# A change to a kernel

A Trainium2 kernel in raw Bass. Each change is traced through the code before it is run; then its result is given, and at the end why.

## The inputs

From the reference program:

~~~python
D_MODEL = 1024
BATCH = 1
SEQ = 2048
DEPTH = 1
CHUNK = 64
SSD_EXPAND = 2
SSD_INNER = SSD_EXPAND * D_MODEL
SSD_HEADDIM = 64
SSD_HEADS = SSD_INNER // SSD_HEADDIM
SSD_GROUPS = 4
SSD_STATE = 128
SSD_CONV = 4
SSD_CONV_DIM = SSD_INNER + 2 * SSD_GROUPS * SSD_STATE
DT_MIN = 0.001
DT_MAX = 0.1
SC_WIDTH = D_MODEL
SC_CONV = 3
N_BRANCHES = 2
_S0 = SSD_INNER
_S1 = _S0 + SSD_CONV_DIM
_S2 = _S1 + SSD_HEADS
_S3 = _S2 + SC_WIDTH
_S4 = _S3 + SC_WIDTH
_S5 = _S4 + SC_WIDTH
IN_DIM = _S5 + N_BRANCHES * D_MODEL
IN_SPLITS = (_S0, _S1, _S2, _S3, _S4, _S5)
N_EXPERTS = 32
TOP_K = 4
EXPERT_FF = D_MODEL
SWIGLU_LIMIT = 7.0
SWIGLU_ALPHA = 1.702
DN_ALPHA = (2.0 * DEPTH) ** 0.25
DN_BETA = (8.0 * DEPTH) ** -0.25
LN_EPS = 1e-5
RMS_EPS = 1e-5
N_ADA = 6
kernel_name = 'hybrid_ssd_shortconv_moe_deepnorm'
_drawn_inputs = setup_inputs
def setup_inputs(seed: int = 0) -> dict:
    key = jax.random.key(seed)
    ks = jax.random.split(key, 26)
    L, D = DEPTH, D_MODEL
    def nrm(k, shape, scale):
        return jax.random.normal(k, shape, jnp.float32) * scale
    dt0 = jnp.exp(jax.random.uniform(ks[7], (L, SSD_HEADS), jnp.float32,
                                     minval=math.log(DT_MIN), maxval=math.log(DT_MAX)))
    return {
        'x': nrm(ks[0], (BATCH, SEQ, D), 1.0),
        'c': nrm(ks[1], (BATCH, D), 1.0),
        'w_ada': nrm(ks[2], (L, D, N_ADA * D), D ** -0.5),
        'b_ada': nrm(ks[3], (L, N_ADA * D), 0.02),
        'w_in': nrm(ks[4], (L, D, IN_DIM), D ** -0.5),
        'conv_ssd_w': nrm(ks[5], (L, SSD_CONV, SSD_CONV_DIM), SSD_CONV ** -0.5),
        'conv_ssd_b': nrm(ks[6], (L, SSD_CONV_DIM), 0.02),
        'dt_bias': dt0 + jnp.log(-jnp.expm1(-dt0)),
        'a_log': jnp.log(jax.random.uniform(ks[8], (L, SSD_HEADS), jnp.float32, minval=1.0, maxval=16.0)),
        'd_skip': 1.0 + nrm(ks[9], (L, SSD_HEADS), 0.02),
        'ssd_norm_w': 1.0 + nrm(ks[10], (L, SSD_INNER), 0.02),
        'w_ssd_out': nrm(ks[11], (L, SSD_INNER, D), DN_BETA * SSD_INNER ** -0.5),
        'conv_short_w': nrm(ks[12], (L, SC_CONV, SC_WIDTH), SC_CONV ** -0.5),
        'w_short_out': nrm(ks[13], (L, SC_WIDTH, D), DN_BETA * SC_WIDTH ** -0.5),
        'b_gate': nrm(ks[14], (L, N_BRANCHES * D), 0.02),
        'w_o': nrm(ks[15], (L, D, D), DN_BETA * D ** -0.5),
        'ln1_g': 1.0 + nrm(ks[16], (L, D), 0.02),
        'ln1_b': nrm(ks[17], (L, D), 0.02),
        'w_router': nrm(ks[18], (L, D, N_EXPERTS), D ** -0.5),
        'b_router': nrm(ks[19], (L, N_EXPERTS), 0.01),
        'w_gu': nrm(ks[20], (L, N_EXPERTS, D, 2 * EXPERT_FF), D ** -0.5),
        'b_gu': nrm(ks[21], (L, N_EXPERTS, 2 * EXPERT_FF), 0.02),
        'w_down': nrm(ks[22], (L, N_EXPERTS, EXPERT_FF, D), DN_BETA * EXPERT_FF ** -0.5),
        'b_down': nrm(ks[23], (L, N_EXPERTS, D), 0.02),
        'ln2_g': 1.0 + nrm(ks[24], (L, D), 0.02),
        'ln2_b': nrm(ks[25], (L, D), 0.02),
    }
def setup_inputs(seed=0):
    import zlib
    import numpy as np
    out = dict(_drawn_inputs(seed))
    spreads = {}
    factors = {'conv_ssd_b': 8.0,
     'd_skip': 25.625,
     'ssd_norm_w': 24.592,
     'b_gate': 8.0,
     'b_router': 4.356,
     'b_gu': 8.0,
     'b_down': 8.0,
     'ln2_g': 8.285,
     'ln2_b': 8.033}
    for name, (base, spread) in spreads.items():
        noise = np.random.default_rng([zlib.crc32(name.encode()), seed]).standard_normal(out[name].shape)
        drawn = base * np.exp(spread * noise) if base else spread * noise
        out[name] = __import__('jax').numpy.asarray(drawn.astype(out[name].dtype))
    for name, factor in factors.items():
        out[name] = (out[name] * factor).astype(out[name].dtype)
    return out
~~~

## The kernel

This version passes the check below. Parts that the changes do not touch are left out, as marked.

~~~python
import math
from contextlib import ExitStack
import concourse.bass as bass
from concourse import mybir
F32 = mybir.dt.float32
F32R = mybir.dt.float32r
I32 = mybir.dt.int32
U32 = mybir.dt.uint32
ALU = mybir.AluOpType
ACT = mybir.ActivationFunctionType
AX = mybir.AxisListType
P = 128
D = 1024
SEQ = 2048
KD = D // P
TT = SEQ // P
INNER = 2 * D
HEADS = 32
HD = 64
GROUPS = 4
HG = HEADS // GROUPS
# ... lines 22 to 24 left out
EXPERTS = 32
TOPK = 4
FF = D
# ... lines 28 to 32 left out
BANK = 512
# ... lines 34 to 39 left out
ROW_XBC = 0
ROW_Z = ROW_XBC + N_XBC
ROW_Q = ROW_Z + N_Z
ROW_GATE = ROW_Q + N_SC
# ... lines 44 to 49 left out
SH1, SC1 = 0, KD
ADA_G1, ADA_SH2, ADA_SC2, ADA_G2 = range(4)
ADA_FIRST = 2 * D // BANK
class Shared:
    pass
def wait(eng, sem, value):
    if isinstance(value, int) and value <= 0:
        return
    eng.wait_ge(sem, value)
def apart(eng, S):
    eng.sem_inc(S.passed, 1)
def pipeline(eng, n, unroll, stages):
# ... lines 62 to 65 left out
    def one(r):
# ... lines 67 to 82 left out
class Chain:
    def __init__(self, eng, sem):
        self.eng, self.sem, self.n, self.k = eng, sem, 0, 0
# ... lines 86 to 88 left out
        self.k += 1
        ins.then_inc(self.sem, 1)
        self.eng.wait_ge(self.sem, self.n + self.k)
    def end(self):
        assert self.k == self.per, (self.k, self.per)
def stack(ctx, nc, phase):
    def sb(name, shape, dt=F32):
        return ctx.enter_context(nc.sbuf_tensor(f"{phase}_{name}", shape, dt))
    def ps(name, shape, dt=F32):
        return ctx.enter_context(nc.psum_tensor(f"{phase}_ps_{name}", shape, dt))
    return sb, ps
def product(pe, out, lhs, rhs, steps):
    parts = ((0, 0), (0, 1), (1, 0))
    for k in range(steps):
# ... lines 103 to 129 stand in the diff
                pool.memset(S.eps[:], EPS).then_inc(consts, 1)
                pool.wait_ge(consts, 2)
                pool.affine_select(out=S.tri[:], in_=S.ones[:], pattern=[[1, P]], compare_op=ALU.is_ge, fill=0.0,
                                   base=0, channel_multiplier=-1).then_inc(consts, 1)
# ... lines 134 to 280 stand in the diff
                        last = act.activation(ht[half][:, k, :], psT[half][:, k, :], ACT.Identity,
# ... lines 282 to 295 stand in the diff
        W = TT * HEADS
        w = sb("w", [P, KD, HEADS])
        w_hi = sb("w_hi", [P, KD, HEADS], F32R)
        w_lo = sb("w_lo", [P, KD, HEADS], F32R)
        bias = sb("bias", [P, HEADS])
        alog = sb("alog", [P, HEADS])
        a = sb("a", [P, HEADS])
        v = sb("v", [P, W])
        av = sb("av", [P, W])
        e = sb("e", [P, W])
        u = sb("u", [P, W])
        um = sb("um", [P, W])
        zero = sb("zero", [P, W])
        ln = sb("ln", [P, W])
        la = sb("la", [P, W])
        acT = sb("acT", [HEADS, SEQ])
        psD = ps("dt", [P, W])
        psA = ps("acum", [P, W])
        psE = ps("total", [P, W])
        psAT = ps("acumT", [HEADS, SEQ])
        loads, w_rounded, w_split, dt_done, link, exp_a, exp_v, ln_u, la_ready, sums, turned, copied, stored, tail = (
# ... lines 317 to 322 left out
        with nc.Block() as block:
            @block.sync
            def _(sp):
                sp.dma_start(w[:], A["w_dt"].rearrange("p (k n) -> p k n", k=KD)).then_inc(loads, 16)
                sp.dma_start(bias[:], A["dt_bias"][0].partition_broadcast(P)).then_inc(loads, 16)
                sp.dma_start(alog[:], A["a_log"][0].partition_broadcast(P)).then_inc(loads, 16)
                sp.wait_ge(copied, 1)
                apart(sp, S)
                sp.dma_start(S.acum_d, acT[:]).then_inc(stored, 16)
                sp.wait_ge(stored, 16)
            @block.tensor
            def _(pe):
                pe.wait_ge(w_split, 1)
                for b in range(SEQ // BANK):
                    product(pe, psAT[:, b * BANK:(b + 1) * BANK], [lambda k, x=x: x[:, k, :] for x in (w_hi, w_lo)],
                            [lambda k, x=x: x[:, k, b * BANK:(b + 1) * BANK] for x in (h_hi, h_lo)], KD).then_inc(heads_done, 1)
# ... lines 339 to 344 left out
                pe.matmul(psE[:], S.ones[:], la[:], start=True, stop=True).then_inc(sums, 1)
# ... lines 346 to 348 left out
                last.then_inc(turned, 1)
            @block.scalar
            def _(act):
                act.wait_ge(loads, 48)
                act.copy(w_hi[:], w[:]).then_inc(w_rounded, 1)
                act.activation(a[:], alog[:], ACT.Exp).then_inc(exp_a, 1)
                for b in range(SEQ // BANK):
                    act.wait_ge(heads_done, b + 1)
                    act.copy(acT[:, b * BANK:(b + 1) * BANK], psAT[:, b * BANK:(b + 1) * BANK]).then_inc(heads_kept, 1)
# ... lines 358 to 365 left out
                act.wait_ge(turned, 1)
                act.copy(acT[:], psAT[:]).then_inc(copied, 1)
                act.wait_ge(tail, 2)
            @block.vector
            def _(dve):
                dve.wait_ge(w_rounded, 1)
                dve.tensor_tensor(w_lo[:], w[:], w_hi[:].bitcast(F32), ALU.subtract).then_inc(w_split, 1)
# ... lines 373 to 397 left out
def project(nc, A, S, sem, sems, h_hi, h_lo):
    with ExitStack() as ctx:
        sb, _ = stack(ctx, nc, "prj")
# ... lines 401 to 405 left out
        w_in, params, w_rounded, w_split, done = sem("prj_w"), sem("prj_params"), sem("prj_w_rounded"), sem("prj_w_split"), sem("prj_done")
        def load_w(sp, n):
            wait(sp, w_split, n)
            apart(sp, S)
            sp.dma_start(w[:], A["w_in_t"][bass.ds(n * P, P), :].rearrange("p (k m) -> p k m", k=KD)).then_inc(w_in, 16)
# ... lines 411 to 420 left out
def whole_tiles(nc, A, S, sem, sems, h_hi, h_lo, w_hi, w_lo, gb, params, w_split, done, load_w, round_w, split_w):
    with ExitStack() as ctx:
        sb, ps = stack(ctx, nc, "prj")
# ... lines 424 to 439 left out
        sums, high, middle, low = (t[0:HEADS, :] for t in (c_sb, cx, ob[0], ob[1]))
# ... lines 441 to 453 left out
        with nc.Block() as block:
            @block.sync
            def _(sp):
# ... lines 457 to 466 left out
                def load(q, s):
                    if not (isinstance(q, int) and 2 * q + s < 2):
                        load_w(sp, 2 * q + s)
# ... lines 470 to 472 left out
            def _(pe):
                def tile(q, s):
                    n = 2 * q + s
                    pe.wait_ge(w_split, n + 1)
                    wait(pe, drained, n - 1)
                    for b in range(TB):
                        last = product(pe, psP[s][:, b * BANK:(b + 1) * BANK],
                                       [lambda k, x=x: x[:, k, :] for x in (w_hi[s], w_lo[s])],
                                       [lambda k, x=x: x[:, k, b * BANK:(b + 1) * BANK] for x in (h_hi, h_lo)], KD)
                    last.then_inc(done, 1)
                pipeline(pe, N_WHOLE, 2, [(0, tile)])
# ... lines 484 to 583 left out
def scan_tiles(nc, A, S, sem, sems, h_hi, h_lo, w_hi, w_lo, gb, w_split, done, load_w, round_w, split_w):
    with ExitStack() as ctx:
        sb, ps = stack(ctx, nc, "ssd")
        GT = HG * HD // P
# ... lines 588 to 590 left out
        STEPS = 3 * KD
        PER = BANKS * STEPS // UNITS
        HALF = PER // 2
# ... lines 594 to 601 left out
        bT, cT = ring("bT", 2, [P, P]), ring("cT", 2, [P, P])
# ... lines 603 to 642 left out
        def bank_rows(B):
            n = B // TB
            row = ROW_Q + n // 3 if is_q(B) else ROW_GATE + n // 3 * 2 + n % 3
# ... lines 646 to 650 left out
        with nc.Block() as block:
            @block.sync
            def _(sp):
                def load_x(u):
                    g, c = place(u)
                    s, cols = u % 2, slice(c * P, (c + 1) * P)
                    wait(sp, turned, u - 1)
                    wait(sp, cs_ready, later(u - 2) if u > 1 else 0)
                    wait(sp, xs_ready, u - 1)
                    apart(sp, S)
                    for dst, row in ((bT[s], ROW_XBC + N_Z + g), (cT[s], ROW_XBC + N_Z + GROUPS + g)):
                        sp.dma_start(dst[:], S.rows_d[row * P:(row + 1) * P, cols]).then_inc(xb_in[s], 16)
                    row = ROW_XBC + g * GT
                    sp.dma_start(xT[s][:], S.rows_d[row * P:(row + GT) * P, cols].rearrange("(a p) t -> p a t", p=P)).then_inc(xb_in[s], 16)
# ... lines 665 to 669 left out
                def load_z(u):
# ... lines 671 to 673 left out
                    row = ROW_Z + g * GT
# ... lines 675 to 698 left out
            def _(pe):
                def bank_step(i):
                    B, k, part = i // STEPS, i % STEPS // 3, i % 3
# ... lines 702 to 723 left out
                def front(u):
                    s = u % 2
                    pe.wait_ge(xb_in[s], 48 * (u // 2 + 1))
                    wait(pe, x_ready, u)
                    wait(pe, b_ready, u)
                    wait(pe, masked, u)
                    for a in range(GT):
                        pe.transpose(psX[:, a * P:(a + 1) * P], xT[s][:, a, :], S.ident[:])
                    pe.transpose(psB[:, 0:P], bT[s][:], S.ident[:])
                    pe.matmul(psB[:, P:2 * P], bT[s][:], cT[s][:], start=True, stop=True).then_inc(turned, 1)
                def back(u):
# ... lines 735 to 741 left out
                    for h in range(HG):
                        rows, cols = slice(h % 2 * HD, (h % 2 + 1) * HD), slice(h // 2 * P, (h // 2 + 1) * P)
# ... lines 744 to 770 left out
            def _(act):
                def decays(u):
                    s, (g, c) = u % 2, place(u)
                    wait(act, y_done, u - 1)
                    for h in range(HG):
                        if h % HH == 0:
                            act.wait_ge(acum_done, 2 * u + h // HH + 1)
                        col = c * HEADS + g * HG + h
# ... lines 779 to 841 left out
                def front(u):
                    s = u % 2
                    dve.wait_ge(turned, u + 1)
                    wait(dve, y_done, u - 1)
                    dve.tensor_tensor(xd[s][:], psX[:].rearrange("p (h d) -> p h d", h=HG),
                                      heads(S.dt, u).unsqueeze(2).to_broadcast([P, HG, HD]), ALU.mult).then_inc(x_ready, 1)
                    dve.wait_ge(b_ready, u + 1)
                    wait(dve, m_ready, u)
                    dve.tensor_tensor(cbm[:], psB[:, P:2 * P], S.tri[:], ALU.mult).then_inc(masked, 1)
# ... lines 851 to 917 left out
def branches(nc, A, S, sem, sems):
    with ExitStack() as ctx:
        sb, ps = stack(ctx, nc, "brn")
# ... lines 921 to 924 left out
        NRAW, NSQ = 8, 4
# ... lines 926 to 932 left out
        HALF = ITEMS // 2
# ... lines 934 to 943 left out
        raw_in, w_in, gates_in = sems("brn_raw", NRAW), sems("brn_w", 2), sems("brn_gates", 2)
# ... lines 945 to 960 left out
                def load_w(u, n, s, tb):
                    for c in range(2):
                        wait(sp, w_split, 2 * u - 1 + c)
                        apart(sp, S)
                        sp.dma_start(w[c][:], A["w_branch_t"][bass.ds(n * P, P), c * HALF * P:(c + 1) * HALF * P]
                                     .rearrange("p (k m) -> p k m", k=HALF)).then_inc(w_in[c], 16)
# ... lines 967 to 971 left out
                def load(u, n, s, tb):
                    load_w(u, n, s, tb)
                    load_gates(u, n, s, tb)
# ... lines 975 to 1132 left out
        sb, ps = stack(ctx, nc, "mix")
# ... lines 1134 to 1145 left out
        xt, r, x1, xn = pair("x", [P, D]), pair("r", [P, D]), pair("x1", [P, D]), pair("xn", [P, D])
        st, mv, sd, rs = pair("st", [P, 2, 6]), pair("mv", [P, 2]), pair("sd", [P, 1]), pair("rs", [P, 1])
# ... lines 1148 to 1150 left out
        psT = ps("t", [P, KD, P])
# ... lines 1152 to 1171 left out
                def load(q, s):
                    t = 2 * q + s
                    wait(sp, summed, t - 1)
                    apart(sp, S)
                    sp.dma_start(mt[s][:], S.mixin_d[:, bass.ds(t * P, P)].rearrange("(k p) t -> p k t", p=P)).then_inc(t_in[s], 16)
                    sp.dma_start(xt[s][:], A["x"][bass.ds(t * P, P), :]).then_inc(t_in[s], 16)
                    if isinstance(q, int) and t == 0:
                        params()
# ... lines 1180 to 1241 left out
                def turn(q, s):
                    t = 2 * q + s
                    pe.wait_ge(h_ready, t + 1)
                    wait(pe, h_kept, t)
                    for k in range(KD):
                        last = pe.transpose(psT[:, k, :], xn[s][:, k * P:(k + 1) * P], S.ident[:])
                    last.then_inc(turned, 1)
# ... lines 1249 to 1313 left out
def route(nc, A, S, sem, sems):
    with ExitStack() as ctx:
        sb, ps = stack(ctx, nc, "rt")
        E = EXPERTS
# ... lines 1318 to 1352 left out
        psR = ps("rank", [P, TT * E])
        psC = ps("count", [P, TT * E])
# ... lines 1355 to 1360 left out
            def _(pool):
                pool.iota(iota_e[:], [[1, E]], base=0, channel_multiplier=0, allow_small_or_imprecise_dtypes=True).then_inc(iotas, 1)
                pool.iota(iota_t[:], [[1, MOE_COLS]], base=0, channel_multiplier=0, allow_small_or_imprecise_dtypes=True).then_inc(iotas, 1)
                pool.iota(iota_p[:], [[1, P]], base=0, channel_multiplier=0, allow_small_or_imprecise_dtypes=True).then_inc(iotas, 1)
                pool.iota(token[:], [[P, TT]], base=1, channel_multiplier=1, allow_small_or_imprecise_dtypes=True).then_inc(iotas, 1)
                pool.iota(spare[:], [[1, 1]], base=SEQ, channel_multiplier=1, allow_small_or_imprecise_dtypes=True).then_inc(iotas, 1)
                pool.affine_select(out=strict[:], in_=S.ones[:], pattern=[[1, P]], compare_op=ALU.is_gt, fill=0.0,
                                   base=0, channel_multiplier=-1).then_inc(iotas, 1)
# ... lines 1369 to 1382 left out
            def _(act):
                act.wait_ge(diffs, 1)
                act.activation(S.probs[:], S.probs[:], ACT.Exp).then_inc(exped, 1)
                for j in range(TT * TOPK):
                    act.wait_ge(token_picks, j + 1)
                    act.activation(pick_col[:, j, 1, :], pick_col[:, j, 0, :], ACT.Identity, scale=ratio[:, j:j + 1]).then_inc(prob_picks, 1)
# ... lines 1389 to 1464 left out
def experts(nc, A, S, sem, sems):
    with ExitStack() as ctx:
        sb, ps = stack(ctx, nc, "moe")
# ... lines 1468 to 1476 left out
        b_gu = sb("b_gu", [P, F2])
# ... lines 1478 to 1482 left out
        rows = sb("rows", [P, D])
# ... lines 1484 to 1486 left out
        psT = ps("t", [P, KD, P])
        home_i = sb("home_i", [P, 1], I32)
        x_in, stored, homed = sem("moe_x"), sem("moe_stored"), sem("moe_homed")
        gu_in, dn_in = sems("moe_gu_in", GL), sems("moe_dn_in", DL)
        bgu_in, picked, gu_hi, gu_lo, dn_hi, dn_lo, gu_used, dn_used, h_turned, \
            h_hi, h_lo, g_added, u_added, u_cut, gated, sig_done, act_ready, a_turned, a_hi, a_lo, rows_kept = (
# ... lines 1493 to 1511 left out
        with nc.Block() as block:
# ... lines 1513 to 1586 left out
            def _(act):
# ... lines 1588 to 1612 left out
                def keep_rows(i):
                    act.wait_ge(dn_used, DN * (i + 1))
                    wait(act, stored, 16 * i)
                    act.activation(rows[:], psD[:], ACT.Identity, scale=S.slot_prob[:, bass.ds(i, 1)]).then_inc(rows_kept, 1)
# ... lines 1617 to 1707 left out
def combine(nc, A, S, sem, sems, out):
    with ExitStack() as ctx:
        sb, ps = stack(ctx, nc, "fin")
# ... lines 1711 to 1714 left out
        st, mv, sd, rs, nb = ring("st", [P, 2, 6]), ring("mv", [P, 2]), ring("sd", [P, 1]), ring("rs", [P, 1]), ring("nb", [P, 1])
# ... lines 1716 to 1724 left out
        psT = ps("dense", [E3, SEQ])
        psB = [ps(f"rest{i}", [P, D]) for i in range(2)]
        par_in, bdn_in, bdn_gated, copied, bdn_high, bdn_ready, turned, dense_high, dense_ready, rested, gated, added, halves, stats, root, inverse, shifted, normed, scaled, ready = (
# ... lines 1728 to 1730 left out
        with nc.Block() as block:
            @block.gpsimd
            def _(pool):
                def offset(q, s):
                    t = SLOT * q + s
                    pool.wait_ge(scaled, t + 1)
                    pool.tensor_tensor(yo[s][:], yo[s][:], lb[:], ALU.add).then_inc(ready, 1)
                pool.wait_ge(par_in, 48)
                pipeline(pool, TT, SLOT, [(3, offset)])
            @block.sync
            def _(sp):
                def load(q, s):
                    t = SLOT * q + s
                    wait(sp, scaled, t - SLOT + 1)
                    apart(sp, S)
                    sp.dma_start(x1[s][:], S.x1_d[bass.ds(t * P, P), :]).then_inc(x1_in[s], 16)
                    sp.dma_start(acc[s][:], S.sum_d[bass.ds(t * P, P), :]).then_inc(acc_in[s], 16)
# ... lines 1748 to 1765 left out
            def _(pe):
# ... lines 1767 to 1773 left out
                def rest(t):
# ... lines 1775 to 1777 left out
                    for c in range(D // BANK):
                        cols = slice(c * BANK, (c + 1) * BANK)
# ... lines 1780 to 1785 left out
            def _(act):
                def take_root(q, s):
                    act.wait_ge(stats, SLOT * q + s + 1)
                    act.activation(sd[s][:], mv[s][:, 1:2], ACT.Sqrt, bias=S.eps[:]).then_inc(root, 1)
                def normalise(q, s):
                    t = SLOT * q + s
                    act.wait_ge(shifted, t + 1)
                    act.activation(acc[s][:], acc[s][:], ACT.Identity, bias=nb[s][:], scale=rs[s][:]).then_inc(normed, 1)
                act.wait_ge(turned, 1)
                act.copy(d_high[:], psT[:]).then_inc(dense_high, 1)
                act.wait_ge(bdn_gated, 2)
                act.copy(b_high[:], b_dn[:]).then_inc(bdn_high, 1)
                act.wait_ge(dense_high, 1)
                act.copy(d_part[0:2 * EXPERTS, :], d_high[0:2 * EXPERTS, :].bitcast(F32)).then_inc(dense_ready, 1)
                act.wait_ge(bdn_high, 1)
                act.copy(b_part[0:EXPERTS, :], b_high[0:EXPERTS, :].bitcast(F32)).then_inc(bdn_ready, 1)
                act.copy(b_part[2 * EXPERTS:E3, :], b_high[2 * EXPERTS:E3, :].bitcast(F32)).then_inc(bdn_ready, 1)
                pipeline(act, TT, SLOT, [(1, take_root), (1, normalise)])
            @block.vector
            def _(dve):
                for i in range(3):
                    dve.tensor_copy(dense3[:, :, i, :], S.dense[:].rearrange("p (t e) -> p t e", e=EXPERTS)).then_inc(copied, 1)
                dve.tensor_scalar(alpha[:], S.ident[:], DN_ALPHA, None, ALU.mult).then_inc(bdn_gated, 1)
# ... lines 1809 to 1811 left out
                low, mid = slice(2 * EXPERTS, E3), slice(EXPERTS, 2 * EXPERTS)
                dve.wait_ge(dense_high, 1)
                dve.tensor_tensor(d_part[low, :], psT[low, :], d_high[low, :].bitcast(F32), ALU.subtract).then_inc(dense_ready, 1)
                dve.wait_ge(bdn_high, 1)
                dve.wait_ge(bdn_gated, 2)
                dve.tensor_tensor(b_part[mid, :], b_dn[mid, :], b_high[mid, :].bitcast(F32), ALU.subtract).then_inc(bdn_ready, 1)
                def blend(q, s):
# ... lines 1819 to 1825 left out
                    for half in range(2):
                        dve.bn_stats(st[s][:, half, :], acc[s][:, half * BANK:(half + 1) * BANK]).then_inc(halves, 1)
                    dve.wait_ge(halves, 2 * (t + 1))
                    apart(dve, S)
                    dve.bn_aggr(mv[s][:], st[s][:]).then_inc(stats, 1)
                def invert(q, s):
                    t = SLOT * q + s
                    dve.wait_ge(root, t + 1)
                    dve.reciprocal(rs[s][:], sd[s][:]).then_inc(inverse, 1)
                    dve.wait_ge(inverse, t + 1)
                    dve.scalar_tensor_tensor(out=nb[s][:], in0=mv[s][:, 0:1], scalar=-1.0, in1=rs[s][:], op0=ALU.mult,
                                             op1=ALU.mult).then_inc(shifted, 1)
                def scale(q, s):
                    t = SLOT * q + s
                    dve.wait_ge(normed, t + 1)
# ... lines 1841 to 1843 left out
def build(nc, A, out):
    with ExitStack() as top:
        in_use = []
        def sem(name):
            in_use.append(nc.alloc_semaphore(name=name))
            return in_use[-1]
# ... lines 1850 to 1853 left out
        def sems(name, n):
            return [sem(f"{name}{i}") for i in range(n)]
        def dram(name, shape, dt=F32):
            return nc.dram_tensor(name, shape, dt).ap()
        S = Shared()
        S.passed = nc.alloc_semaphore(name="passed")
        S.ada_d = dram("ada_scratch", (1, 4 * D))
        S.rows_d = dram("rows_scratch", (N_ROWS * P, SEQ))
        S.acum_d = dram("acum_scratch", (HEADS, SEQ))
        S.parts_d = dram("parts_scratch", (3 * HEADS, SEQ))
        S.y_d = dram("y_scratch", (INNER, SEQ))
        S.mixin_d = dram("mixin_scratch", (D, SEQ))
        S.x1_d = dram("x1_scratch", (SEQ, D))
        S.h2_d = dram("h2_scratch", (SEQ, D))
        S.b_gu_d = dram("b_gu_scratch", (EXPERTS, 2 * FF))
        S.sum_d = dram("sum_scratch", (SEQ + P, D))
        sb, _ = stack(top, nc, "keep")
        S.ident = sb("ident", [P, P])
        S.tri = sb("tri", [P, P])
        S.ones = sb("ones", [P, P])
        S.eps = sb("eps", [P, 1])
        with ExitStack() as ctx:
# ... lines 1876 to 1882 stand in the diff
            S.chunk_decay = sb("chunk_decay", [P, TT * HEADS])
            with ExitStack() as hctx:
# ... lines 1885 to 1891 stand in the diff
        sb, _ = stack(top, nc, "keep")
        S.probs = sb("probs", [P, TT * TOPK])
        S.logits = sb("logits", [P, TT * EXPERTS])
        S.dense = S.logits
        S.slot_token = sb("slot_token", [P, MOE_COLS], I32)
        S.slot_home = sb("slot_home", [P, MOE_COLS], I32)
        S.slot_prob = sb("slot_prob", [P, MOE_COLS])
        S.expert = sb("expert", [P, MOE_COLS], I32)
        S.fresh = sb("fresh", [P, MOE_COLS], I32)
        S.tiles = sb("tiles", [P, 1], I32)
        branches(nc, A, S, sem, sems)
        mix_out(nc, A, S, sem, sems)
        route(nc, A, S, sem, sems)
        experts(nc, A, S, sem, sems)
        combine(nc, A, S, sem, sems, out)
        in_use.append(S.passed)
        release_semaphores()
def layouts(i):
# ... lines 1910 to 1913 left out
    w_in = i["w_in"][0]
    short = w_in[:, s2:s2 + 3 * D].reshape(D, 3, N_SC, P)
    gates = w_in[:, s2 + 3 * D:].reshape(D, N_SC, 2, P)
    late = np.concatenate([gates, short[:, 0].reshape(D, N_SC, 1, P)], axis=2)
    w_main = np.concatenate([w_in[:, z1:s1], w_in[:, 0:z1], short[:, 1:3].transpose(0, 2, 1, 3).reshape(D, 2 * D),
                             late.reshape(D, 3 * D)], axis=1)
    def col_tiles(w, width=P):
        rows, n = w.shape
        return w.reshape(rows // P, P, n // width, width).transpose(2, 1, 0, 3).reshape(n // width * P, rows // P * width)
    def expert_rows(w, rows):
        e, k, n = w.shape
        return w.reshape(e, rows // P, k // rows, P, n).transpose(0, 1, 3, 2, 4).reshape(e * rows, k // rows * n)
    def columns(v):
        return v.reshape(-1, P).T
# ... lines 1928 to 1934 stand in the diff
        "conv_w": i["conv_ssd_w"][0].reshape(CONV, N_XBC, P).transpose(2, 1, 0).reshape(P, N_XBC * CONV),
        "conv_b": columns(i["conv_ssd_b"][0]),
        "short_w": i["conv_short_w"][0].reshape(SCONV, N_SC, P).transpose(2, 1, 0).reshape(P, N_SC * SCONV),
        "b_gateT": columns(i["b_gate"][0]),
        "dt_bias": i["dt_bias"],
        "a_log": i["a_log"],
        "d_skipT": columns(np.repeat(i["d_skip"][0], HD)),
        "ssd_norm_wT": columns(i["ssd_norm_w"][0]),
        "w_branch_t": col_tiles(np.concatenate([i["w_ssd_out"][0], i["w_short_out"][0]], axis=0)),
        "w_o": i["w_o"][0],
        "ln1_g": i["ln1_g"], "ln1_b": i["ln1_b"],
        "w_router_t": col_tiles(i["w_router"][0], EXPERTS),
        "b_router": i["b_router"],
        "w_gu_t": expert_rows(i["w_gu"][0], GU_ROWS),
        "b_gu": i["b_gu"][0],
# ... lines 1950 to 1958 left out
    arrays, A = {}, {}
# ... lines 1960 to 1962 left out
        A[name] = nc.dram_tensor(f"in_{name}", a.shape, mybir.dt.from_np(a.dtype), kind="ExternalInput").ap()
# ... lines 1964 to 1967 left out
~~~

## The check

Each version is built for the chip and then run in the instruction-level simulator with its race detector on. The run must end, and the outputs must be finite and agree with the reference within bounds. A version can fail by a data race, a semaphore race, a deadlock, NaN or inf, wrong values, a read of memory that it has not written, or a refusal by the build. The simulator fills memory that was never written with NaN and refuses most reads of bytes that still belong to an earlier tile.

## Change 1, to the kernel above

~~~diff
--- before.py
+++ after.py
@@ -103,27 +103,63 @@
         for n, (a, b) in enumerate(parts):
             last = pe.matmul(out, lhs[a](k), rhs[b](k), start=(k == 0 and n == 0), stop=(k == steps - 1 and n == 2))
     return last
-def modulation(nc, A, S, sem, sems):
+def front(nc, A, S, sem, sems, h_hi, h_lo):
     with ExitStack() as ctx:
-        sb, ps = stack(ctx, nc, "mod")
+        sb, ps = stack(ctx, nc, "nin")
+        R = 4
+        GROUP = 4
+        W = GROUP * BANK
+        NG = 6 * D // W
+        NWA = 4
+        STRIP = P // GROUP
+        assert (NG - 1) * KD == TT and W == 2 * D
         cT = sb("cT", [P, KD])
-        rows = sb("rows", [1, ADA_FIRST * BANK])
-        wa = [sb(f"w{b}", [P, KD, BANK]) for b in range(ADA_FIRST)]
-        b_gu = sb("b_gu", [EXPERTS, 2 * FF])
-        psR = [ps(f"row{b}", [P, BANK]) for b in range(ADA_FIRST)]
-        psT = ps("cols", [P, BANK])
-        small_in, consts, silu_done, row_done, row_added, turned, table = (
-            sem(f"mod_{n}") for n in ("small_in", "consts", "silu", "row", "row_added", "turned", "table"))
-        bgu_in, bgu_plus, bgu_out = sem("mod_bgu_in"), sem("mod_bgu_plus"), sem("mod_bgu_out")
-        w_in = sems("mod_w", ADA_FIRST)
+        b_col = sb("b_col", [P, 2 * KD])
+        xt = [sb(f"x{i}", [P, D]) for i in range(R)]
+        st = [sb(f"st{i}", [P, 2, 6]) for i in range(R)]
+        mv = [sb(f"mv{i}", [P, 2]) for i in range(R)]
+        sd = [sb(f"sd{i}", [P, 1]) for i in range(R)]
+        rs = [sb(f"rs{i}", [P, 1]) for i in range(R)]
+        ht = [sb(f"h{i}", [P, KD, P]) for i in range(2)]
+        wa = [sb(f"w{i}", [P, W]) for i in range(NWA)]
+        kept = [sb(f"kept{g}", [P, BANK]) for g in range(2)]
+        bias = [sb(f"bias{g}", [P, BANK]) for g in range(1, NG)]
+        b_up = sb("b_up", [EXPERTS, FF])
+        psT = [ps(f"t{i}", [P, KD, P]) for i in range(2)]
+        psR = [ps(f"row{i}", [P, BANK]) for i in range(NG)]
+        psC = ps("cols", [P, 2 * KD])
+        x_in, w_in = sems("nin_x", R), sems("nin_w", NWA)
+        small_in, col_in, consts, silu_done, chunk_done, first_kept, turned, biased, table, bias_in, row_kept, row_added, plus_one, row_out = (
+            sem(f"nin_{n}") for n in ("small", "col", "consts", "silu", "chunk", "first_kept", "turned", "biased", "table", "bias",
+                                      "row_kept", "row_added", "plus_one", "row_out"))
+        bgu_in, bgu_plus, bgu_out = sem("nin_bgu_in"), sem("nin_bgu_plus"), sem("nin_bgu_out")
+        halves, stats, sqrt_done, inverse, normed, transposed, modulated, rounded, split = (
+            sem(f"nin_{n}") for n in ("halves", "stats", "sqrt", "inverse", "normed", "transposed", "modulated", "rounded", "split"))
+        def strip(t, j):
+            return t[j * STRIP:j * STRIP + 1, :]
         with nc.Block() as block:
             @block.sync
             def _(sp):
+                def load_w(i):
+                    g, k = i // KD, i % KD
+                    wait(sp, chunk_done, i - NWA + 1)
+                    apart(sp, S)
+                    sp.dma_start(wa[i % NWA][:], A["w_ada"][k * P:(k + 1) * P, g * W:(g + 1) * W]).then_inc(w_in[i % NWA], 16)
+                def load_x(t):
+                    wait(sp, transposed, t - R + 1)
+                    apart(sp, S)
+                    sp.dma_start(xt[t % R][:], A["x"][t * P:(t + 1) * P, :]).then_inc(x_in[t % R], 16)
                 sp.dma_start(cT[:], A["cT"]).then_inc(small_in, 16)
-                sp.dma_start(rows[:], A["b_ada"][0:1, 0:ADA_FIRST * BANK]).then_inc(small_in, 16)
-                for b in range(ADA_FIRST):
-                    sp.dma_start(wa[b][:], A["w_ada_t"][b].rearrange("p (k n) -> p k n", k=KD)).then_inc(w_in[b], 16)
-                sp.dma_start(b_gu[:], A["b_gu"]).then_inc(bgu_in, 16)
+                for i in range(KD):
+                    load_w(i)
+                    if i == NWA - 1:
+                        sp.dma_start(b_col[:], A["b_adaT"]).then_inc(col_in, 16)
+                for t in range(R):
+                    load_x(t)
+                for t in range(TT):
+                    load_w(KD + t)
+                    if t + R < TT:
+                        load_x(t + R)
             @block.gpsimd
             def _(pool):
                 pool.memset(S.ones[:], 1.0).then_inc(consts, 1)
@@ -134,147 +170,72 @@
                 pool.affine_select(out=S.ident[:], in_=S.ones[:], pattern=[[1, P]], compare_op=ALU.is_equal, fill=0.0,
                                    base=0, channel_multiplier=-1).then_inc(consts, 1)
                 pool.wait_ge(consts, 4)
+                pool.wait_ge(chunk_done, KD)
+                pool.dma_start(b_up[:], A["b_gu"][:, FF:2 * FF]).then_inc(bgu_in, 16)
+                for g in range(1, NG):
+                    for j in range(GROUP):
+                        b = g * GROUP + j
+                        pool.dma_start(strip(bias[g - 1], j), A["b_ada"][0:1, b * BANK:(b + 1) * BANK]).then_inc(bias_in, 16)
+                pool.dma_start(S.b_gu_d[:, 0:FF], A["b_gu"][:, 0:FF]).then_inc(bgu_out, 16)
                 pool.wait_ge(bgu_in, 16)
-                pool.tensor_scalar(b_gu[:, FF:2 * FF], b_gu[:, FF:2 * FF], 1.0, None, ALU.add).then_inc(bgu_plus, 1)
+                pool.tensor_scalar(b_up[:], b_up[:], 1.0, None, ALU.add).then_inc(bgu_plus, 1)
                 pool.wait_ge(bgu_plus, 1)
                 apart(pool, S)
-                pool.dma_start(S.b_gu_d, b_gu[:]).then_inc(bgu_out, 16)
-                pool.wait_ge(bgu_out, 16)
-            @block.scalar
-            def _(act):
-                act.wait_ge(small_in, 32)
-                act.activation(S.silu_c[:], cT[:], ACT.Silu).then_inc(silu_done, 1)
+                pool.dma_start(S.b_gu_d[:, FF:2 * FF], b_up[:]).then_inc(bgu_out, 16)
+                pool.wait_ge(bias_in, 16 * GROUP * (NG - 1))
+                plus = 0
+                for g in range(1, NG):
+                    for j in range(GROUP):
+                        b = (g - 1) * GROUP + j
+                        if b * BANK // D == ADA_SC2:
+                            plus += 1
+                            one = S.ones[j * STRIP:j * STRIP + 1, 0:1].to_broadcast([1, BANK])
+                            pool.tensor_tensor(strip(bias[g - 1], j), strip(bias[g - 1], j), one, ALU.add).then_inc(plus_one, 1)
+                            pool.wait_ge(plus_one, plus)
+                        pool.wait_ge(row_kept, b + 1)
+                        pool.tensor_tensor(strip(bias[g - 1], j), strip(kept[g % 2], j), strip(bias[g - 1], j), ALU.add).then_inc(row_added, 1)
+                        pool.wait_ge(row_added, b + 1)
+                        apart(pool, S)
+                        pool.dma_start(S.ada_d[0:1, b * BANK:(b + 1) * BANK], strip(bias[g - 1], j)).then_inc(row_out, 16)
+                pool.wait_ge(row_out, 16 * GROUP * (NG - 1))
+                pool.wait_ge(bgu_out, 32)
             @block.tensor
             def _(pe):
-                pe.wait_ge(silu_done, 1)
-                for b in range(ADA_FIRST):
-                    pe.wait_ge(w_in[b], 16)
-                    for k in range(KD):
-                        last = pe.matmul(psR[b][0:1, :], S.silu_c[:, k:k + 1], wa[b][:, k, :], start=(k == 0), stop=(k == KD - 1))
-                    last.then_inc(row_done, 1)
-                pe.wait_ge(consts, 4)
-                for b in range(ADA_FIRST):
-                    pe.wait_ge(row_added, b + 1)
-                    for j in range(b * BANK // P, (b + 1) * BANK // P):
-                        last = pe.matmul(psT[:, j:j + 1], rows[:, j * P:(j + 1) * P], S.ones[0:1, 0:1], start=True, stop=True)
-                last.then_inc(turned, 1)
-            @block.vector
-            def _(dve):
-                dve.wait_ge(small_in, 32)
-                for b in range(ADA_FIRST):
-                    dve.wait_ge(row_done, b + 1)
-                    part = rows[:, b * BANK:(b + 1) * BANK]
-                    dve.tensor_tensor(part, psR[b][0:1, :], part, ALU.add).then_inc(row_added, 1)
-                dve.wait_ge(turned, 1)
-                dve.tensor_copy(S.modT[:, SH1:SH1 + KD], psT[:, SH1:SH1 + KD]).then_inc(table, 1)
-                dve.tensor_scalar(S.modT[:, SC1:SC1 + KD], psT[:, SC1:SC1 + KD], 1.0, None, ALU.add).then_inc(table, 1)
-                dve.wait_ge(table, 2)
-def norm_in(nc, A, S, sem, sems, h_hi, h_lo):
-    with ExitStack() as ctx:
-        sb, ps = stack(ctx, nc, "nin")
-        R = 4
-        xt = [sb(f"x{i}", [P, D]) for i in range(R)]
-        st = [sb(f"st{i}", [P, 2, 6]) for i in range(R)]
-        mv = [sb(f"mv{i}", [P, 2]) for i in range(R)]
-        sd = [sb(f"sd{i}", [P, 1]) for i in range(R)]
-        rs = [sb(f"rs{i}", [P, 1]) for i in range(R)]
-        ht = [sb(f"h{i}", [P, KD, P]) for i in range(2)]
-        wa = [sb(f"w{i}", [P, KD, BANK]) for i in range(2)]
-        row = [sb(f"row{i}", [1, BANK]) for i in range(2)]
-        kept = [sb(f"kept{i}", [1, BANK]) for i in range(2)]
-        psT = [ps(f"t{i}", [P, KD, P]) for i in range(2)]
-        psR = [ps(f"row{i}", [P, BANK]) for i in range(2)]
-        x_in, w_in, bias_in, row_out = sems("nin_x", R), sems("nin_w", 2), sems("nin_bias", 2), sems("nin_row_out", 2)
-        halves, stats, sqrt_done, inverse, normed, transposed, modulated, rounded, split, row_done, row_kept, row_added = (
-            sem(f"nin_{n}") for n in ("halves", "stats", "sqrt", "inverse", "normed", "transposed", "modulated",
-                                      "rounded", "split", "row", "row_kept", "row_added"))
-        plus_one = sem("nin_plus_one")
-        BLOCKS = 6 * D // BANK - ADA_FIRST
-        assert 2 * BLOCKS == TT
-        with nc.Block() as block:
-            @block.sync
-            def _(sp):
-                def load(q, s):
-                    t = R * q + s
-                    wait(sp, transposed, t - R + 1)
-                    apart(sp, S)
-                    sp.dma_start(xt[s][:], A["x"][bass.ds(t * P, P), :]).then_inc(x_in[s], 16)
-                pipeline(sp, TT, R, [(0, load)])
-            @block.gpsimd
-            def _(pool):
-                def load(i):
-                    s, b = i % 2, ADA_FIRST + i
-                    wait(pool, row_done, i - 1)
-                    pool.dma_start(wa[s][:], A["w_ada_t"][b].rearrange("p (k n) -> p k n", k=KD)).then_inc(w_in[s], 16)
-                    wait(pool, row_out[s], 16 * (i // 2))
-                    pool.dma_start(row[s][:], A["b_ada"][0:1, b * BANK:(b + 1) * BANK]).then_inc(bias_in[s], 16)
-                def add(i):
-                    s = i % 2
-                    pool.wait_ge(bias_in[s], 16 * (i // 2 + 1))
-                    pool.wait_ge(row_kept, i + 1)
-                    if i * BANK // D == ADA_SC2:
-                        pool.tensor_tensor(row[s][:], row[s][:], S.ones[0:1, 0:1].to_broadcast([1, BANK]), ALU.add).then_inc(plus_one, 1)
-                        pool.wait_ge(plus_one, i - ADA_SC2 * D // BANK + 1)
-                    pool.tensor_tensor(row[s][:], kept[s][:], row[s][:], ALU.add).then_inc(row_added, 1)
-                    pool.wait_ge(row_added, i + 1)
-                    pool.dma_start(S.ada_d[0:1, i * BANK:(i + 1) * BANK], row[s][:]).then_inc(row_out[s], 16)
-                load(0)
-                for i in range(BLOCKS):
-                    if i + 1 < BLOCKS:
-                        load(i + 1)
-                    add(i)
-                for s in range(2):
-                    pool.wait_ge(row_out[s], 16 * BLOCKS // 2)
-            @block.vector
-            def _(dve):
-                def statistics(q, s):
-                    t = R * q + s
-                    dve.wait_ge(x_in[s], 16 * (q + 1))
-                    for half in range(2):
-                        dve.bn_stats(st[s][:, half, :], xt[s][:, half * BANK:(half + 1) * BANK]).then_inc(halves, 1)
-                    dve.wait_ge(halves, 2 * (t + 1))
-                    apart(dve, S)
-                    dve.bn_aggr(mv[s][:], st[s][:]).then_inc(stats, 1)
-                def norm(q, s):
-                    t = R * q + s
-                    dve.wait_ge(sqrt_done, t + 1)
-                    dve.reciprocal(rs[s][:], sd[s][:]).then_inc(inverse, 1)
-                    dve.wait_ge(inverse, t + 1)
-                    dve.tensor_scalar(xt[s][:], xt[s][:], mv[s][:, 0:1], rs[s][:], ALU.subtract,
-                                      ALU.mult).then_inc(normed, 1)
-                def low(q, s):
-                    t = R * q + s
-                    dve.wait_ge(rounded, t + 1)
-                    cols = bass.ds(t * P, P)
-                    dve.tensor_tensor(h_lo[:, :, cols], ht[s % 2][:], h_hi[:, :, cols].bitcast(F32),
-                                      ALU.subtract).then_inc(split, 1)
-                pipeline(dve, TT, R, [(0, statistics), (1, norm), (3, low)])
-                dve.wait_ge(split, TT)
-            @block.tensor
-            def _(pe):
-                def turn(q, s):
-                    t = R * q + s
+                def chunk(i):
+                    g, k = i // KD, i % KD
+                    pe.wait_ge(w_in[i % NWA], 16 * (i // NWA + 1))
+                    for j in range(GROUP):
+                        last = pe.matmul(strip(psR[g], j), S.silu_c[:, k:k + 1], wa[i % NWA][:, j * BANK:(j + 1) * BANK],
+                                         start=k == 0, stop=k == KD - 1)
+                    last.then_inc(chunk_done, 1)
+                def turn(t):
                     pe.wait_ge(normed, t + 1)
                     wait(pe, modulated, t - 1)
                     for k in range(KD):
-                        last = pe.transpose(psT[s % 2][:, k, :], xt[s][:, k * P:(k + 1) * P], S.ident[:])
+                        last = pe.transpose(psT[t % 2][:, k, :], xt[t % R][:, k * P:(k + 1) * P], S.ident[:])
                     last.then_inc(transposed, 1)
-                def ada_row(q, s):
-                    if s % 2:
-                        r = s // 2
-                        pe.wait_ge(w_in[r], 16 * (q + 1))
-                        wait(pe, row_kept, 2 * q + r - 1)
-                        for k in range(KD):
-                            last = pe.matmul(psR[r][0:1, :], S.silu_c[:, k:k + 1], wa[r][:, k, :], start=(k == 0), stop=(k == KD - 1))
-                        last.then_inc(row_done, 1)
-                pipeline(pe, TT, R, [(0, turn), (0, ada_row)])
+                pe.wait_ge(silu_done, 1)
+                for i in range(KD):
+                    chunk(i)
+                pe.wait_ge(consts, 4)
+                pe.wait_ge(first_kept, GROUP)
+                for j in range(GROUP):
+                    wait(pe, turned, j)
+                    for m in range(BANK // P):
+                        c = j * BANK // P + m
+                        last = pe.matmul(psC[:, c:c + 1], strip(kept[0], j)[:, m * P:(m + 1) * P],
+                                         S.ones[j * STRIP:j * STRIP + 1, 0:1], start=True, stop=True)
+                    last.then_inc(turned, 1)
+                for t in range(TT):
+                    turn(t)
+                    chunk(KD + t)
             @block.scalar
             def _(act):
-                def root(q, s):
-                    act.wait_ge(stats, R * q + s + 1)
-                    act.activation(sd[s][:], mv[s][:, 1:2], ACT.Sqrt, bias=S.eps[:]).then_inc(sqrt_done, 1)
-                def modulate(q, s):
-                    t, half = R * q + s, s % 2
+                def root(t):
+                    act.wait_ge(stats, t + 1)
+                    act.activation(sd[t % R][:], mv[t % R][:, 1:2], ACT.Sqrt, bias=S.eps[:]).then_inc(sqrt_done, 1)
+                def modulate(t):
+                    half = t % 2
                     act.wait_ge(transposed, t + 1)
                     wait(act, split, t - 1)
                     for k in range(KD):
@@ -282,14 +243,66 @@
                                               bias=S.modT[:, SH1 + k:SH1 + k + 1], scale=S.modT[:, SC1 + k:SC1 + k + 1])
                     last.then_inc(modulated, 1)
                     act.wait_ge(modulated, t + 1)
-                    act.copy(h_hi[:, :, bass.ds(t * P, P)], ht[half][:]).then_inc(rounded, 1)
-                def keep_row(q, s):
-                    if s % 2:
-                        r = s // 2
-                        act.wait_ge(row_done, 2 * q + r + 1)
-                        wait(act, row_added, 2 * q + r - 1)
-                        act.copy(kept[r][:], psR[r][0:1, :]).then_inc(row_kept, 1)
-                pipeline(act, TT, R, [(0, root), (2, modulate), (2, keep_row)])
+                    act.copy(h_hi[:, :, t * P:(t + 1) * P], ht[half][:]).then_inc(rounded, 1)
+                def keep_rows(g):
+                    act.wait_ge(chunk_done, (g + 1) * KD)
+                    for j in range(GROUP):
+                        act.copy(strip(kept[g % 2], j), strip(psR[g], j)).then_inc(row_kept, 1)
+                act.wait_ge(small_in, 16)
+                act.activation(S.silu_c[:], cT[:], ACT.Silu).then_inc(silu_done, 1)
+                act.wait_ge(consts, 4)
+                act.wait_ge(chunk_done, KD)
+                for j in (2, 3):
+                    act.copy(strip(kept[0], j), strip(psR[0], j)).then_inc(first_kept, 1)
+                for t in range(TT + 2):
+                    if t < TT:
+                        root(t)
+                    if t == 2:
+                        act.wait_ge(table, 2)
+                    if t >= 2:
+                        modulate(t - 2)
+                        if (t - 1) % KD == 0:
+                            keep_rows((t - 1) // KD)
+            @block.vector
+            def _(dve):
+                def statistics(t):
+                    s = t % R
+                    dve.wait_ge(x_in[s], 16 * (t // R + 1))
+                    for half in range(2):
+                        dve.bn_stats(st[s][:, half, :], xt[s][:, half * BANK:(half + 1) * BANK]).then_inc(halves, 1)
+                    dve.wait_ge(halves, 2 * (t + 1))
+                    apart(dve, S)
+                    dve.bn_aggr(mv[s][:], st[s][:]).then_inc(stats, 1)
+                def norm(t):
+                    s = t % R
+                    dve.wait_ge(sqrt_done, t + 1)
+                    dve.reciprocal(rs[s][:], sd[s][:]).then_inc(inverse, 1)
+                    dve.wait_ge(inverse, t + 1)
+                    dve.tensor_scalar(xt[s][:], xt[s][:], mv[s][:, 0:1], rs[s][:], ALU.subtract,
+                                      ALU.mult).then_inc(normed, 1)
+                def low(t):
+                    dve.wait_ge(rounded, t + 1)
+                    cols = slice(t * P, (t + 1) * P)
+                    dve.tensor_tensor(h_lo[:, :, cols], ht[t % 2][:], h_hi[:, :, cols].bitcast(F32),
+                                      ALU.subtract).then_inc(split, 1)
+                dve.wait_ge(chunk_done, KD)
+                for j in (0, 1):
+                    dve.tensor_copy(strip(kept[0], j), strip(psR[0], j)).then_inc(first_kept, 1)
+                for t in range(TT + 3):
+                    if t < TT:
+                        statistics(t)
+                    if t == 0:
+                        dve.wait_ge(turned, GROUP)
+                        dve.wait_ge(col_in, 16)
+                        dve.tensor_tensor(S.modT[:, SH1:SH1 + KD], psC[:, SH1:SH1 + KD], b_col[:, SH1:SH1 + KD], ALU.add).then_inc(table, 1)
+                        dve.tensor_tensor(b_col[:, SC1:SC1 + KD], psC[:, SC1:SC1 + KD], b_col[:, SC1:SC1 + KD], ALU.add).then_inc(biased, 1)
+                        dve.wait_ge(biased, 1)
+                        dve.tensor_scalar(S.modT[:, SC1:SC1 + KD], b_col[:, SC1:SC1 + KD], 1.0, None, ALU.add).then_inc(table, 1)
+                    if 0 < t <= TT:
+                        norm(t - 1)
+                    if t >= 3:
+                        low(t - 3)
+                dve.wait_ge(split, TT)
 def decay(nc, A, S, sem, sems, h_hi, h_lo):
     with ExitStack() as ctx:
         sb, ps = stack(ctx, nc, "dec")
@@ -1876,7 +1889,6 @@
             sb, _ = stack(ctx, nc, "table")
             S.modT = sb("modT", [P, 2 * KD])
             S.silu_c = sb("silu_c", [P, KD])
-            modulation(nc, A, S, sem, sems)
             S.dt = sb("dt", [P, TT * HEADS])
             S.acum = sb("acum", [P, TT * HEADS])
             S.decay = sb("decay", [P, TT * HEADS])
@@ -1885,7 +1897,7 @@
                 sb, _ = stack(hctx, nc, "h")
                 h_hi = sb("hi", [P, KD, SEQ], F32R)
                 h_lo = sb("lo", [P, KD, SEQ], F32R)
-                norm_in(nc, A, S, sem, sems, h_hi, h_lo)
+                front(nc, A, S, sem, sems, h_hi, h_lo)
                 decay(nc, A, S, sem, sems, h_hi, h_lo)
                 project(nc, A, S, sem, sems, h_hi, h_lo)
         release_semaphores()
@@ -1928,7 +1940,8 @@
     return {
         "x": i["x"][0],
         "cT": columns(i["c"][0]),
-        "w_ada_t": col_tiles(i["w_ada"][0], BANK).reshape(6 * D // BANK, P, KD * BANK),
+        "w_ada": i["w_ada"][0],
+        "b_adaT": columns(i["b_ada"][0][:2 * D]),
         "b_ada": i["b_ada"],
         "w_in_t": col_tiles(w_main),
         "w_dt": col_tiles(w_in[:, s1:s2], HEADS),
~~~

### Trace

1. The hunks in order.
   - Hunk 1 replaces the head of `modulation` with that of `front`: `cT`, `b_col`, rings of 4 for `xt/st/mv/sd/rs`, 2 `ht`, 4 `wa` of [128, 2048], 2 `kept`, 2 `bias`, `b_up`; PSUM `psT` x2, `psR` x3, `psC`. The sync queue gets loops `load_w` and `load_x`.
   - Hunk 2 rewrites the Pool tail (`bgu_in/plus/out`, `bias_in`, `plus_one`, `row_added`, `row_out`), the PE body (`chunk_done`, `turned`, `transposed`) and the ACT head.
   - Hunk 3 writes the ACT loop and the DVE body (`first_kept`, `table`, `biased`, statistics/norm/low).
   - Hunks 4 and 5 drop the `modulation` call and call `front`. Hunk 6 replaces `w_ada_t` by `w_ada` and adds `b_adaT`.

2. SBUF space, in bytes per partition. h_hi+h_lo 131072; xt 16384; ht 8192; wa 32768; kept 4096; bias 4096; b_up 4096: 200704. ident/tri/ones/eps 1540; modT+silu_c 96; dt, acum, decay, chunk_decay 8192. Small ones: st 192, mv 32, sd 16, rs 16, cT 32, b_col 64, together 352. The sum is 210884. Rounding small tensors to 32 bytes adds about 400, near 211300. The Trainium skill's SBUF page puts usable space at about 208 KiB, 212992, so it fits by about 1.7 KB.

3. PSUM space. `psT` takes 2 x 4 KiB = 4 banks, `psR` 3 (NG = 6144/2048 = 3), `psC` at most 1: 8 of 8. The assert reads 2*8 == 16 and 2048 == 2048; both hold.

4. `chunk` opens four accumulation groups in one bank: `strip(psR[g], j)` sits at partitions 0, 32, 64, 96. Does the `start` of j=1 clear j=0's bits? The Trainium skill's PSUM page makes the cleared region bank x the 32-partition quadrants written, and calls groups in different quadrants independent. M=1 stays in one quadrant, so k=1..7 add properly. All have K=128, hence no differing row tiles, and 96 is a permitted column start.

5. `psC` matmuls have K=1 from partition 32j and write 128 partitions of one bank: four different row tiles. Different row tiles of one tiling mode must not overlap in one bank and quadrant. `wait(pe, turned, j)` stands before each j: j=1 needs turned 1, raised by the last of the four matmuls of j=0. MATMULs on PE complete in program order, so all four are done. Each column has its own start=True and no accumulation. That wait closes the hazard. Weights and moving operand both start at 32j.

6. `psR[0]` is read at once by DVE (j 0, 1) and ACT (j 2, 3). Is this a bank conflict? DVE touches quadrants 0 and 1, ACT quadrants 2 and 3, and different quadrants of one bank may be accessed together. Both wait `chunk_done` 8, and PE never writes `psR[0]` again. PE waits `first_kept` 4, the total of all four increments, so it cannot be met early.

7. Weight ring. Load i waits `chunk_done` >= i-3: load 4 waits 1 (chunk 0 done), load 12 waits 9, load 23 waits 20 (chunk 19 done, same slot 3). Chunk i waits `w_in[i%4]` >= 16*(i//4+1); i=23 gives 96. The slot's previous DMA finished before its chunk, so only one is in flight per semaphore.

8. Can the sync order deadlock? Loads 0..7 need only chunks 0..4, which need `silu_done`, hence `small_in` 16. Then x 0..3. At t: `load_w(8+t)` needs chunk_done t+5; `load_x(t+4)` needs transposed t+1. At t=4 weight 12 needs chunk 8, behind turn(0), whose x is loaded. At t=11 x 15 needs transposed 12, turn(11), whose x was issued at t=7. PE's `chunk(8+t)` needs the weight issued after `load_x(t+3)`, which needs transposed t, already behind PE. No cycle.

9. DVE/ACT/PE loop. DVE at t=0 runs statistics(0), then waits `turned` 4, which needs its own earlier `first_kept` copies and ACT's: both precede. ACT's root(0), root(1) need no table; t=2 waits `table` 2. DVE at t does low(t-3), needing modulate(t-3) at ACT t-1. ACT modulate(t-2) needs turn(t-2), hence norm(t-2) at DVE t-1, and split t-3 from low(t-4). Last trips: ACT t=17 modulate(15); DVE t=18 low(15), split 16. It runs through.

10. Ring reuse. x t waits transposed t-3, turn(t-4), which followed the norm. root(t) overwrites sd[t%4] after stats t+1; DVE had by then waited `inverse` for t-2. `ht` and `psT`: split t-1 and modulated t-1 release the two-deep slots. Each is covered.

11. `keep_rows`: (t-1)%8==0 at t=9 (g=1, chunk_done 16) and t=17 (g=2, chunk_done 24). Chunk 15 follows turn(7) and chunk 23 follows turn(15), both ahead. g=2 overwrites `kept[0]`, read by PE in `psC`; PE's `turned` 4, then DVE's `table` 2, then ACT's wait orders it. Pool reads `kept[1]` for g=1 and `kept[0]` for g=2 after `row_kept` b+1.

12. Pool. `bias_in` wants 16*4*2 = 128, and eight DMAs supply it; only the total is waited on. b=4,5 give b*512//1024 = 2 = ADA_SC2, so plus is 1, 2. Operands of each add share partition 32j, in SBUF only. `row_out` 128 is drained; `bgu_out` has two disjoint column halves and is waited at 32. `b_up` is read after `bgu_in` 16 and stored after `bgu_plus` 1.

13. Values. `w_ada[k*P:(k+1)*P, g*W:(g+1)*W]` meets `silu_c[:, k]` = silu(c[k*128+p]). Column c = 4j+m of `psC` holds row element 512j+128m+p, which equals `b_adaT` column c. SC1 gets bias, waits `biased`, then +1. Each DVE `tensor_tensor` add has one PSUM input. `ada_d` block b takes bias column block 4+b, as the old code did.

14. Removed waits and names. The old `bgu_out` and `row_out` drains have counterparts; `eps` is read after ACT's consts 4, `ident` after PE's. Inner functions named `front` are local and do not hide the module one from `build`. Any other user of `w_ada_t` would sit in unprinted lines; none is printed. Semaphores fall from 37 to 34.

15. Weighing. No fault was met. The riskiest new accesses are the row-tiled writes into `psC`, closed by `wait(pe, turned, j)`, and the shared `psR[0]` bank, closed by the quadrant split. A stricter view of partition 96 or of bank sharing remains as residual risk, with the narrow space margin. The forecast is a pass.

Verdict before the run: it passes the check (chance of passing: 82 in 100).

### Result

The version passed the check. It also gave the right result on a Trainium2 chip.

## Why change 1 passed

A near version failed with a data race:

~~~text
RaceCondition: Single-core race (core 0)
READ(keep_eps) without proper synchronization with prior op WRITE(keep_eps) which is Pool instruction #6, but this READ is only synchronized with Pool instructions through #4.
Prior Instruction I-169 :  PL Memset out=[dt.float32@keep_eps_set:[[1, 128], [1, 1]]] mode=Const constant=925353388  update:S[nin_consts]++1
Current Instruction I-547 : ACT Activation wait:S[nin_stats]>=1 out=[dt.float32@nin_sd0_set:[[1, 128], [1, 1]]] in=[dt.float32@nin_mv0_set+1:[[2, 128], [1, 1]], dt.float32@keep_eps_set:[[1, 128], [1, 1]], 1, 0] func=ActivationFunctionType.Sqrt  update:S[nin_sqrt]++1
~~~

From that version to this one:

~~~diff
--- before.py
+++ after.py
@@ -251,4 +251,5 @@
                 act.wait_ge(small_in, 16)
                 act.activation(S.silu_c[:], cT[:], ACT.Silu).then_inc(silu_done, 1)
+                act.wait_ge(consts, 4)
                 act.wait_ge(chunk_done, KD)
                 for j in (2, 3):
~~~

The easiest place to break was `S.eps`. Pool writes it with `pool.memset(S.eps[:], EPS).then_inc(consts, 1)`, and ACT reads it as the bias in `root`. In the old kernel write and read sat in separate blocks, `modulation` and `norm_in`. Pool waited `consts` 4 in the first, and the block boundary likely ordered the rest. `front` puts both into one block, so ACT needs its own edge to Pool.

The near version lacks exactly `act.wait_ge(consts, 4)`. ACT's other waits before `root(0)` do not supply the edge. `small_in` comes from a DMA. `chunk_done` 8 is reached before PE's own `consts` wait. `stats` 1 comes from `statistics(0)`, which DVE runs before it waits `turned`. The message names that pair: I-169, the Memset of `keep_eps`, Pool #6, and I-547, the Sqrt with `wait:S[nin_stats]>=1`, ordered with Pool only through #4.

With the line, 4 is the total of the four increments (ones, eps, tri, ident), so the memset is complete before the read.

The deciding rule comes from the message and the architecture page: engines are ordered only by semaphores, and a wait on one engine does not serve another unless a chain of waits carries it.

The trace in hindsight. Step 14 decided it: "`eps` is read after ACT's consts 4" is the edge whose absence made the near version race, though step 15 ranks other accesses as riskiest.

Step 8 is false in one count: "Loads 0..7 need only chunks 0..4". Load 7 waits `chunk_done` 7-4+1 = 4, so the chunks are 0..3. The no-deadlock finding stands.

The remaining recounts hold: 210884 bytes, 8 banks, 37 and 34 semaphores.

The pass and the chip result settle step 15's doubts about partition 96, bank sharing and the narrow space. Step 14 leaves other users of `w_ada_t` to unprinted lines; the passing build shows none missing.

To carry over. When two blocks are merged into one, list every constant that one engine sets up and another reads, and find for each reading engine a wait, its own or carried through a chain, that stands before its first read.
